# A change to a kernel

A Trainium2 kernel in raw Bass. Each change is traced through the code before it is run; then its result is given, and at the end why.

## The inputs

From the reference program:

~~~python
D_MODEL = 2048
BATCH = 1
SEQ = 256
DEPTH = 1
N_MEM = 256
MLA_HEADS = 16
QK_NOPE_DIM = 128
QK_ROPE_DIM = 64
V_HEAD_DIM = 128
KV_LORA_RANK = 512
QK_HEAD_DIM = QK_NOPE_DIM + QK_ROPE_DIM
SOFTMAX_SCALE = QK_HEAD_DIM ** -0.5
ROPE_THETA = 10000.0
Q_BLOCK = 128
LRU_WIDTH = D_MODEL
LRU_BLOCKS = 16
LRU_BLOCK_DIM = LRU_WIDTH // LRU_BLOCKS
LRU_CONV_WIDTH = 4
LRU_C = 8.0
X_HEADS = 4
X_HEAD_DIM = 128
D_FF = 5632
FFN_CONV_WIDTH = 3
EPS = 1e-6
Q_COLS = MLA_HEADS * QK_HEAD_DIM
IN_SIZES = (Q_COLS, KV_LORA_RANK, QK_ROPE_DIM, LRU_WIDTH, LRU_WIDTH, D_MODEL, D_MODEL)
IN_COLS = sum(IN_SIZES)
IN_SPLIT_IDX = tuple(int(v) for v in np.cumsum(IN_SIZES)[:-1])
kernel_name = "hybrid_mla_rglru_gated_merge_layer"
~~~

The reference program's inputs, by name, type and shape:

~~~text
x: float32 [1, 256, 2048]
mem: float32 [1, 256, 2048]
positions: int32 [1, 256]
g_pre_mix: float32 [1, 2048]
g_post_mix: float32 [1, 2048]
w_in: float32 [1, 2048, 11840]
g_ckv: float32 [1, 512]
w_ukv: float32 [1, 512, 4096]
w_o_mla: float32 [1, 2048, 2048]
w_conv_lru: float32 [1, 4, 2048]
b_conv_lru: float32 [1, 2048]
w_rg: float32 [1, 16, 128, 128]
b_rg: float32 [1, 16, 128]
w_ig: float32 [1, 16, 128, 128]
b_ig: float32 [1, 16, 128]
lru_lambda: float32 [1, 2048]
w_o_lru: float32 [1, 2048, 2048]
w_out: float32 [1, 2048, 2048]
g_pre_x: float32 [1, 2048]
g_post_x: float32 [1, 2048]
g_mem: float32 [1, 2048]
w_cq: float32 [1, 2048, 512]
w_ck: float32 [1, 2048, 512]
w_cv: float32 [1, 2048, 512]
w_co: float32 [1, 512, 2048]
g_pre_ffn: float32 [1, 2048]
g_post_ffn: float32 [1, 2048]
w_up: float32 [1, 2048, 11264]
w_fconv: float32 [1, 3, 11264]
b_fconv: float32 [1, 11264]
w_down: float32 [1, 5632, 2048]
~~~

## The kernel

This version passes the check below. Parts that the changes do not touch are left out, as marked.

~~~python
from contextlib import ExitStack
import concourse.bass as bass
from concourse import mybir
F32 = mybir.dt.float32
F32R = mybir.dt.float32r
I32 = mybir.dt.int32
ALU = mybir.AluOpType
ACT = mybir.ActivationFunctionType
AX = mybir.AxisListType.X
P = 128
D = 2048
T = 256
KT = D // P
HEADS, NOPE, ROPE = 16, 128, 64
QH = NOPE + ROPE
RANK = 512
RT = RANK // P
# ... lines 18 to 24 left out
OFF_CKV = HEADS * QH
OFF_LX = OFF_CKV + RANK + ROPE
# ... lines 27 to 40 left out
G_PRE_MIX, G_POST_MIX, G_PRE_X, G_POST_X, G_MEM, G_PRE_FFN, G_POST_FFN, B_CONV = range(0, 128, 16)
W_CONV, B_RG, B_IG, LAM, G_CKV = 128, 192, 208, 224, 240
# ... lines 43 to 61 left out
    def t(self, i, j):
        return i * self.tiles + self.t0 + j
# ... lines 64 to 67 left out
class Tally:
    def __init__(self, eng, sem):
        self.eng, self.sem, self.n, self.off = eng, sem, 0, 0
    def mark(self, ins):
        ins.then_inc(self.sem, 1)
        self.n += 1
        return ins
    def now(self):
        return self.off + self.n
    def wait(self):
        self.eng.wait_ge(self.sem, self.now())
    def link(self, ins):
        self.mark(ins)
        self.wait()
PH_A = Phase(None, 1, [0] * 7 + [5])
PH_Q0 = Phase(PH_A, 1, [0, 0, 0, 3])
PH_UKV = Phase(PH_Q0, 2, [4] * 4)
PH_Q = Phase(PH_UKV, HEADS // 2 - 1, [0, 0, 0, 3])
# ... lines 86 to 100 left out
def build(nc, a, out):
    def w3(ap):
        return ap.rearrange("(k p) c -> p k c", p=P)
    w_in, w_ukv, w_om, w_ol, w_out = (w3(a[n][0]) for n in ("w_in", "w_ukv", "w_o_mla", "w_o_lru", "w_out"))
# ... lines 105 to 111 left out
    with ExitStack() as ctx:
        def sb(name, shape, dt=F32):
            return ctx.enter_context(nc.sbuf_tensor(name, shape, dt))
        def sem(name):
            return ctx.enter_context(nc.semaphore(name))
        raw = sb("raw", [P, SLOTS, 2048])
        wsp = sb("wsp", [P, SLOTS, 2, 2048], F32R)
        hsp = sb("hsp", [P, KT, 2 * T], F32R)
        asp = sb("asp", [P, KT, 2 * T], F32R)
        big_a = sb("big_a", [P, KT, T])
        big_b = sb("big_b", [P, KT, T])
        scr = sb("scr", [P, 4096])
        cr = sb("cr", [P, 4, T])
# ... lines 125 to 131 stand in the diff
        cur = sb("cur", [P, 512])
        st = sb("st", [P, 96])
        nst = sb("nst", [P, 4, 20])
        ps = ctx.enter_context(nc.psum_tensor("ps", [P, 8, 512], F32))
        def s(c, n=1):
            return scr[:, c * T:(c + n) * T]
        a_tok = big_a[:, :, :].rearrange("p (m k) t -> p m (k t)", m=2)
        b_tok = big_b[:, :, :].rearrange("p (m k) t -> p m (k t)", m=2)
        out_sb = raw[:, 0:2, :]
        x3_tok, y_tok = a_tok, b_tok
# ... lines 142 to 147 stand in the diff
        SQ = [s(10 + j) for j in range(4)]
        PR = [scr[:, 384 * e:384 * e + 384] for e in range(2)]
        PT = [scr[:, 2048 + 384 * e:2048 + 384 * e + 384] for e in range(2)]
        QRAW, QROPE, ROTT = s(11), s(12), s(13)
        QN = [s(14), s(15)]
        VC = scr[:, 768:1280].rearrange("p (m e d) -> p m e d", m=2, e=2)
        KC = [cur[:, e * T:(e + 1) * T] for e in range(2)]
        GW = cur[:, :].rearrange("p (g e j) -> p g e j", g=2, e=2)
        XR, XC, RG, IG = ([s(n), s(n + 1)] for n in (0, 2, 4, 6))
# ... lines 157 to 166 left out
        UR, UC = [s(0), s(1), s(4), s(5)], [s(2), s(3), s(6), s(7)]
        HID = [s(12), s(13)]
        landed = [sem(f"landed{n}") for n in range(SLOTS)]
        hi_done, lo_done, gemm_step = sem("hi_done"), sem("lo_done"), sem("gemm_step")
        cross_done, tile_out = sem("cross_done"), sem("tile_out")
        dve_self, pool_self = sem("dve_self"), sem("pool_self")
        x_in = [sem(f"x_in{n}") for n in range(8)]
        par_in, pos_in, gate_w_in, mem_in, x2_in = (
            sem(n) for n in ("par_in", "pos_in", "gate_w_in", "mem_in", "x2_in"))
# ... lines 176 to 181 stand in the diff
            sem(n) for n in ("ckv_sq", "ckv_sum", "ckv_norm", "ckv_hi", "ckv_lo"))
        var_ready, root_ready = sem("var_ready"), sem("root_ready")
        angle_ready, table_ready = sem("angle_ready"), sem("table_ready")
        rot_done, roped = sem("rot_done"), sem("roped")
        scores_done, neg_max, exps_done, sums_inv, probs_ready, probs_turned, probs_copied, pv_done, o_hi, o_lo = (
            sem(n) for n in ("scores_done", "neg_max", "exps_done", "sums_inv", "probs_ready", "probs_turned",
                             "probs_copied", "pv_done", "o_hi", "o_lo"))
        gate_done = sem("gate_done")
        conv_done, gates_mm, gates_act, lru_t, lru_root, lru_a, lru_scan, y_act, hrg, hrg_hi, hrg_lo = (
            sem(n) for n in ("conv_done", "gates_mm", "gates_act", "lru_t", "lru_root", "lru_a", "lru_scan",
                             "y_act", "hrg", "hrg_hi", "hrg_lo"))
        lru_rc = sem("lru_rc")
        olg_sig, merged_out, m_hi, m_lo = sem("olg_sig"), sem("merged_out"), sem("m_hi"), sem("m_lo")
        mem_sq, mem_scaled, mem_turned, mem_hi, mem_lo = (
            sem(n) for n in ("mem_sq", "mem_scaled", "mem_turned", "mem_hi", "mem_lo"))
        rms_ready = sem("rms_ready")
        g_mix_in, wo_mm, wo_sq, wo_gain = (sem(n) for n in ("g_mix_in", "wo_mm", "wo_sq", "wo_gain"))
        x2_out, x2_sq, x2_scale, x2_turned, x2_hi, x2_lo = (
            sem(n) for n in ("x2_out", "x2_sq", "x2_scale", "x2_turned", "x2_hi", "x2_lo"))
        g_x_in, co_mm, co_sq, co_gain, diag_made = (sem(n) for n in ("g_x_in", "co_mm", "co_sq", "co_gain", "diag_made"))
        x3_turned, x3_hi, x3_lo, x3_out, x3_sq, rr_mm = (
            sem(n) for n in ("x3_turned", "x3_hi", "x3_lo", "x3_out", "x3_sq", "rr_mm"))
        up_ready, up_bias, up_conv, gelu_done, hid_out, hid_hi, hid_lo = (
            sem(n) for n in ("up_ready", "up_bias", "up_conv", "gelu_done", "hid_out", "hid_hi", "hid_lo"))
        dn_done, y_out, g_in = sem("dn_done"), sem("y_out"), sem("g_in")
        fin_sq, fin_out = sem("fin_sq"), sem("fin_out")
# ... lines 208 to 224 left out
        def load_rows(eng, rows):
            eng.wait_ge(prow_zero, 1)
            for tile, at, name in rows:
                src = a[name]
                if name == "w_fconv":
                    for kk in range(3):
                        eng.dma_start(PROW[0:2 * FT, tile + kk, :], src[0, kk].rearrange("(r c) -> r c", c=P)).then_inc(par_in, 16)
                    continue
                if name == "w_conv_lru":
                    src = src[0].rearrange("k (r c) -> (k r) c", c=P)
                elif name in ("b_rg", "b_ig"):
                    src = src[0]
                else:
                    src = src[0].rearrange("(r c) -> r c", c=P)
                n = src.shape[0]
                eng.dma_start(PROW[at:at + n, tile, :], src).then_inc(par_in, 16)
        def xst(h, n):
            at = 64 + 8 * h + 2 * n
# ... lines 243 to 264 left out
        def _(sp):
            def piece(ph, i, c, k, cols, src):
                if not isinstance(i, int) or ph.p(i, c) >= SLOTS:
                    sp.wait_ge(lo_done, ph.p(i, c) - SLOTS + 1)
                slot = (ph.p0 + c) % SLOTS
                dst = raw[:, slot, 0:k * cols].rearrange("p (k c) -> p k c", k=k)
                sp.dma_start(dst, src).then_inc(landed[slot], 16)
# ... lines 272 to 274 left out
            def plain(ph, w, base=0):
                def body(i):
                    for c in range(4):
                        wide(ph, i, c, w, i * 512 + base + (c // 2) * T)
                rounds(sp, ph, body)
            def q_cols(ph, unit0):
                def body(i):
                    for c in range(4):
# ... lines 283 to 294 stand in the diff
                    piece(PH_UKV, i, c, RT, 512, w_ukv[:, :, bass.ds(i * 2048 + c * 512, 512)])
            rounds(sp, PH_UKV, ukv)
            q_cols(PH_Q, 1)
            plain(PH_GM, w_in, OFF_GM)
            plain(PH_OM, w_om)
            def lru(i):
                for c in range(4):
                    wide(PH_LRU, i, c, w_in, i * T + (OFF_LX if c < 2 else OFF_LY))
# ... lines 303 to 327 left out
            sp.wait_ge(lo_done, PIECES)
            sp.dma_start(g_row, a["g_post_ffn"].to_broadcast([P, D])).then_inc(g_in, 16)
            for m in range(2):
                for b in range(4):
                    sp.wait_ge(fin_out, 4 * m + b + 1)
                    cols = slice(b * 512, (b + 1) * 512)
                    sp.dma_start(out_tok[:, m, cols], out_sb[:, m, cols]).then_inc(out_stored, 16)
            sp.wait_ge(out_stored, 128)
        @block.tensor
        def _(pe):
            last_in = {}
            def enter(ph, banks):
                need = max([last_in[b] + 1 for n, b in enumerate(banks)
                            if b in last_in and last_in[b] > ph.t0 + n - len(banks)] or [0])
                if need:
                    pe.wait_ge(tile_out, need)
                for n, b in enumerate(banks):
                    last_in[b] = ph.t_end - len(banks) + n
            def claim(ph, i, j, back=4):
                if not isinstance(i, int) or ph.t(i, j) >= back:
                    pe.wait_ge(tile_out, ph.t(i, j) + 1 - back)
# ... lines 349 to 388 left out
            def wide_unit(ph, i, u, src, between=None, ready=None):
                for c in (2 * u, 2 * u + 1):
                    wide_piece(ph, i, c, src, ready, paced=ready is not None)
                    if between:
                        between(c)
            def plain(ph, src):
                enter(ph, [0, 1, 2, 3])
                def body(i):
# ... lines 397 to 411 stand in the diff
                mm.then_inc(done, 1)
            def turn_x(ks):
                for k in ks:
                    if k % 4 == 0:
# ... lines 416 to 422 stand in the diff
                slot = c % SLOTS
                wv = [wsp[:, slot, part, 0:2 * (RANK + ROPE)].rearrange("p (k c) -> p k c", k=2) for part in range(2)]
                pe.wait_ge(x_lo, 2 * c + 2)
                for j in range(5):
                    for k in range(2):
                        def lhs(part, _, k=k, j=j):
                            at = min(j * P, RANK + ROPE - P)
                            return wv[part][:, k, at:at + P]
                        f, l = c == 0 and k == 0, c == 7 and k == 1
# ... lines 432 to 437 stand in the diff
                    if c == 0:
                        claim(ph, i, n, 3)
                    def lhs(part, k):
                        w = wsp[:, c % SLOTS, part, 0:8 * QH].rearrange("p (k c) -> p k c", k=4)
                        return w[:, k, j * P:(j + 1) * P]
                    feature_tile(ph, i, c, n, j, c % SLOTS, lhs, 4 * c, 4, hsp, c == 0, c == 3, c == 3 or n == 2)
            def ckv_stats():
                pe.wait_ge(ckv_sq, RT)
# ... lines 446 to 453 stand in the diff
            q_piece(PH_Q0, 0, 0)
            ckv_stats()
            for c in range(1, 4):
                q_piece(PH_Q0, 0, c)
            def ukv(i):
                for c in range(4):
                    arrive(PH_UKV, i, c)
                    wv = [wsp[:, c, part, :].rearrange("p (k e c) -> p k e c", k=RT, e=2) for part in range(2)]
# ... lines 462 to 465 left out
                    both = wsp[:, c, :, :].rearrange("p h (k e c) -> p h k e c", k=RT, e=2)
                    for m in range(2):
                        claim(PH_UKV, i, 4 * c + 2 + m)
                        def rhs(k, two):
                            return both[:, :, k, :, P:2 * P] if two else wv[0][:, k, :, P:2 * P]
                        token_tile(PH_UKV, 2 + m, m, rhs, 0, RT, asp, True, True, True)
            pe.wait_ge(ckv_lo, RT)
            enter(PH_UKV, [0, 1, 2, 3])
# ... lines 474 to 495 stand in the diff
                    for b in range(3):
                        mm = pe.transpose(ps[:, 5 + 2 * e, b * P:(b + 1) * P], PR[e][:, b * P:(b + 1) * P], ident[:, :])
                    mm.then_inc(probs_turned, 1)
# ... lines 499 to 506 left out
            pe.wait_ge(tile_out, PH_UKV.t_end)
# ... lines 508 to 517 left out
            pe.wait_ge(o_lo, HEADS // 2)
# ... lines 519 to 536 left out
            def o_lru(i):
                wide_unit(PH_OL, i, 0, hsp)
                pe.wait_ge(hrg_lo, KT)
# ... lines 540 to 551 left out
            for p in range(16):
# ... lines 553 to 555 left out
                if p == 8:
                    pe.wait_ge(mem_lo, KT)
                for k in (2 * (p % 8), 2 * (p % 8) + 1):
                    for m in range(2):
                        if p == 0 and k == 0:
                            pe.wait_ge(tile_out, PH_OL.t_end - 2 + 2 * m)
                        for b in range(2):
                            at = (k % 2) * 1024 + b * 512
# ... lines 564 to 661 left out
            for n, ((f0, fn), up, dn) in enumerate(zip(GROUPS, PH_UP, PH_DN)):
# ... lines 663 to 665 left out
                def up_round(i, first=False, second=False):
                    def x3_ready(k):
                        pe.wait_ge(x3_lo, KT + k + 1)
# ... lines 669 to 675 left out
                    if first:
                        pe.wait_ge(x3_lo, 2 * KT)
# ... lines 678 to 689 left out
                for k in range(fn - 4):
# ... lines 691 to 693 left out
                    for m in (1, 0):
                        if k == 0 and m == 0:
                            pe.wait_ge(tile_out, up.t_end)
# ... lines 697 to 715 left out
                    for b in range(4):
                        for c, k in enumerate(last_ks):
                            mm = dn_mm(c, k, 1, b, False, c == 3)
                        mm.then_inc(dn_done, 1)
# ... lines 720 to 727 stand in the diff
            def hi(ph, i, c):
                p0 = ph.p0 + c
                if isinstance(i, int) and ph.p(i, c) >= PIECES:
                    return
                if c >= SLOTS and c - SLOTS < ph.n:
                    act.wait_ge(gemm_step, ph.g(i, ph.used[c - SLOTS]))
                elif not isinstance(i, int) or ph.g(i, 0) > 0:
# ... lines 735 to 737 left out
                act.activation(wsp[:, p0 % SLOTS, 0, 0:n], raw[:, p0 % SLOTS, 0:n], ACT.Copy).then_inc(hi_done, 1)
            def cross(ph, i, j, slot=None, bank=None, scaled=None):
# ... lines 740 to 742 left out
                if not isinstance(i, int) or ph.t(i, j) >= 3:
                    act.wait_ge(tile_out, ph.t(i, j) - 2)
                if scaled is not None:
                    act.wait_ge(up_ready, scaled)
                act.activation(cr[:, slot, :], ps[:, bank, T:2 * T], ACT.Copy).then_inc(cross_done, 1)
# ... lines 748 to 755 left out
            act.wait_ge(consts_made, 1)
# ... lines 757 to 765 left out
            def x_high(ks):
                for k in ks:
                    act.wait_ge(x_turned, k - k % 2 + 2)
                    act.activation(hsp[:, k, 0:T], ps[:, 5 + k // 2 % 3, (k % 2) * T:(k % 2 + 1) * T], ACT.Copy,
                                   scale=par[:, G_PRE_MIX + k:G_PRE_MIX + k + 1]).then_inc(x_hi, 1)
            x_high(range(6))
            for c in range(8):
# ... lines 773 to 781 stand in the diff
                act.wait_ge(tile_out, j + 1)
# ... lines 783 to 792 stand in the diff
                               scale=par[:, G_CKV + j:G_CKV + j + 1]).then_inc(ckv_hi, 1)
            hi(PH_Q0, 0, 4)
            hi(PH_Q0, 0, 5)
            for n, b in enumerate(Q_ORDER):
                cross(PH_Q0, 0, n, slot=n, bank=b)
            def ukv(i):
                for c in range(4):
                    hi(PH_UKV, i, c + LEAD)
                    for j in range(4):
# ... lines 802 to 807 stand in the diff
                    act.wait_ge(neg_max, u * 2 + e + 1)
                    for q in range(2):
                        n = 2 * e + q
                        blk = PR[e][:, P * q:P * q + P * (q + 1)]
                        act.activation(blk, blk, ACT.Exp, bias=st[:, 12 + n:13 + n],
                                       accum_out=st[:, 16 + n:17 + n]).then_inc(exps_done, 1)
                between(0)
                hi(ph, i, 4)
                for e in range(2):
                    act.wait_ge(probs_turned, u * 2 + e + 1)
                    act.activation(PT[e], ps[:, 5 + 2 * e, 0:384], ACT.Copy).then_inc(probs_copied, 1)
# ... lines 819 to 821 left out
                act.activation(asp[:, bass.ds(u * 2, 2), 0:T], ps[:, 6, :].rearrange("p (e t) -> p e t", e=2),
                               ACT.Copy).then_inc(o_hi, 1)
# ... lines 824 to 828 left out
            def gm_tiles(i, part):
                for e in range(2):
                    cross(PH_GM, i, 2 * part + e)
                for e in range(2):
                    act.wait_ge(tile_out, PH_GM.t(i, 2 * part + e + 1))
# ... lines 834 to 846 left out
            for m in range(2):
                act.activation(scr[:, 2048:4096], b_tok[:, m, :], ACT.Square, accum_out=st[:, m:m + 1]).then_inc(mem_sq, 1)
# ... lines 849 to 851 left out
            def y_gelu(i):
                for e in range(2):
                    act.wait_ge(tile_out, PH_LRU.t(i, 0) + 3 + e)
                    act.activation(YY[e], YY[e], ACT.Gelu_apprx_tanh).then_inc(y_act, 1)
            def y_hi(i):
                for e in range(2):
                    act.wait_ge(hrg, i * 2 + e + 1)
                    act.activation(asp[:, bass.ds(i * 2 + e, 1), 0:T].rearrange("p a t -> p (a t)"), YY[e],
                                   ACT.Copy).then_inc(hrg_hi, 1)
            def lru(i):
# ... lines 862 to 871 left out
                for e in range(2):
                    act.wait_ge(gates_mm, i * 2 + e + 1)
                    for g, (buf, b) in enumerate(((RG, B_RG), (IG, B_IG))):
                        act.activation(buf[e], ps[:, 4 + e, g * T:(g + 1) * T], ACT.Sigmoid,
                                       bias=par[:, bass.ds(i * 2 + b + e, 1)]).then_inc(gates_act, 1)
                for e in range(2):
                    act.wait_ge(gates_act, i * 4 + 2 * e + 2)
                    act.activation(TH[e], RG[e], ACT.Tanh, scale=par[:, bass.ds(i * 2 + LAM + e, 1)]).then_inc(lru_t, 1)
# ... lines 880 to 913 left out
            def mem_high(ks):
                for k in ks:
                    act.wait_ge(mem_turned, k - k % 2 + 2)
                    act.activation(asp[:, k, 0:T], ps[:, 4 + (k // 2) % 4, (k % 2) * T:(k % 2 + 1) * T], ACT.Copy,
                                   scale=par[:, G_MEM + k:G_MEM + k + 1]).then_inc(mem_hi, 1)
# ... lines 919 to 940 left out
            def x2_high(ks):
                for k in ks:
                    act.wait_ge(x2_turned, k - k % 2 + 2)
                    act.activation(hsp[:, k, 0:T], ps[:, 4 + (k // 2) % 4, (k % 2) * T:(k % 2 + 1) * T], ACT.Copy,
                                   scale=par[:, G_PRE_X + k:G_PRE_X + k + 1]).then_inc(x2_hi, 1)
# ... lines 946 to 1004 left out
            def x3_high(m, groups):
                for n in groups:
                    bank, k0, kn = X3_BANKS[m][n]
                    act.wait_ge(x3_turned, 4 * m + n + 1)
                    for k in range(k0, k0 + kn):
                        act.activation(asp[:, k, m * P:(m + 1) * P], ps[:, bank, (k - k0) * P:(k - k0 + 1) * P], ACT.Copy,
                                       scale=par[:, G_PRE_FFN + k:G_PRE_FFN + k + 1]).then_inc(x3_hi, 1)
# ... lines 1012 to 1024 left out
            for n, ((f0, fn), up, dn) in enumerate(zip(GROUPS, PH_UP, PH_DN)):
                def up_round(i, first=False, split=False):
# ... lines 1027 to 1062 left out
                    for e in range(2):
                        act.wait_ge(hid_out, i * 2 + f0 + e + 1)
                        act.activation(hsp[:, bass.ds(i * 2 + e, 1), 0:T].rearrange("p a t -> p (a t)"), HID[e],
                                       ACT.Copy).then_inc(hid_hi, 1)
# ... lines 1067 to 1078 left out
            for m in range(2):
                for b in range(4):
                    act.wait_ge(y_out, 8 * (len(GROUPS) - 1) + 4 * m + b + 1)
                    act.activation(sq_junk[:, b * 512:(b + 1) * 512], y_tok[:, m, b * 512:(b + 1) * 512], ACT.Square,
                                   accum_out=st[:, 40 + 4 * m + b:41 + 4 * m + b]).then_inc(fin_sq, 1)
                root(9 + m, st[:, 4 + m:5 + m], st[:, 2 + m:3 + m])
        @block.vector
        def _(dve):
            own = Tally(dve, dve_self)
            def lo(ph, i, c):
                p0 = ph.p0 + c
                if isinstance(i, int) and ph.p(i, c) >= PIECES:
                    return
                dve.wait_ge(hi_done, ph.p(i, c) + 1)
                n, slot = piece_size(ph, c), p0 % SLOTS
                dve.tensor_tensor(wsp[:, slot, 1, 0:n], raw[:, slot, 0:n], wsp[:, slot, 0, 0:n].bitcast(F32),
                                  ALU.subtract).then_inc(lo_done, 1)
# ... lines 1096 to 1102 left out
            def small_rms(n, src_sem, count):
                dve.wait_ge(src_sem, count)
                dve.tensor_scalar(st[:, 2:4], st[:, 0:2], 1.0 / D, EPS, ALU.mult, ALU.add).then_inc(var_ready, 1)
                dve.wait_ge(root_ready, n)
                newton(st[:, 2:4], st[:, 4:6], st[:, 6:8], st[:, 26:28])
            def newton(v, root_, r0, r):
# ... lines 1109 to 1112 left out
                ins = dve.tensor_tensor(r, r, r0, ALU.mult)
                ins.then_inc(rms_ready, 1)
                rms_n[0] += 1
                dve.wait_ge(rms_ready, rms_n[0])
            rms_n = [0]
            def rms(n, sum_sem, count, bank, width):
                dve.wait_ge(sum_sem, count)
# ... lines 1120 to 1132 stand in the diff
                own.link(dve.tensor_reduce(v, nst[:, norm, 0:8].rearrange("p (m b) -> p m b", m=2)[:, ms, :], AX, ALU.add))
                dve.tensor_scalar(v, v, 1.0 / D, EPS, ALU.mult, ALU.add).then_inc(var_ready, 1)
# ... lines 1135 to 1140 stand in the diff
                    dve.tensor_scalar(x, x, nst[:, 3, 14 + m:15 + m], None, ALU.mult).then_inc(x_scaled, 1)
            def x_low(ks):
                for k in ks:
                    dve.wait_ge(x_hi, k - k % 2 + 2)
                    dve.scalar_tensor_tensor(out=hsp[:, k, T:2 * T], in0=ps[:, 5 + k // 2 % 3, (k % 2) * T:(k % 2 + 1) * T],
# ... lines 1146 to 1174 stand in the diff
                    own.link(dve.tensor_scalar(SIN, COS, 1.0 / (2 * PI), MAGIC, ALU.mult, ALU.add))
                    own.link(dve.tensor_scalar(SIN, SIN, -MAGIC, None, ALU.add))
                    for part in TWO_PI:
                        own.link(dve.scalar_tensor_tensor(out=COS, in0=SIN, scalar=-part, in1=COS, op0=ALU.mult, op1=ALU.add))
                    own.link(dve.tensor_scalar(SIN, COS, 3.1415925, -3.1415925, ALU.min, ALU.max))
                    own.link(dve.scalar_tensor_tensor(out=COS, in0=SIN, scalar=-1.0, in1=SIN, op0=ALU.mult, op1=ALU.max))
                    dve.tensor_scalar(COS, COS, -1.0, PI / 2, ALU.mult, ALU.add).then_inc(angle_ready, 2)
            for j in range(RT):
                add(PH_A, 0, j, CKV[j], slot=(j + 3) % 4, bank=j).then_inc(tile_out, 1)
            dve.wait_ge(cross_done, 5)
# ... lines 1185 to 1198 stand in the diff
            dve.wait_ge(tile_out, 5)
            rotate(1, KR, KRAW)
            for j in range(RT):
                dve.wait_ge(ckv_hi, j + 1)
                dve.scalar_tensor_tensor(out=asp[:, j, T:2 * T], in0=CKV[j], scalar=par[:, G_CKV + j:G_CKV + j + 1],
# ... lines 1204 to 1209 stand in the diff
                         2: [(low, QN[1], high), (high, QRAW, high)]}
                for n, b in enumerate(Q_ORDER):
                    dve.wait_ge(cross_done, ph.t(i, n) + 1)
                    if b == 0:
                        ins = dve.tensor_tensor(QN[0], ps[:, b, 0:T], cr[:, n, :], ALU.add)
                    else:
                        for src, dst, to in moves[b]:
                            ins = dve.tensor_tensor(dst[to, :], ps[src, b, 0:T], cr[src, n, :], ALU.add)
                    ins.then_inc(tile_out, 1)
            q_out(PH_Q0, 0)
            def ukv(i):
                for c in range(4):
                    lo(PH_UKV, i, c + LEAD)
                    for j in range(2):
                        add(PH_UKV, i, 4 * c + j, tile_at(big_a, i * 8 + 2 * c + j)).then_inc(tile_out, 1)
                    for m in range(2):
                        add(PH_UKV, i, 4 * c + 2 + m, b_tok[:, m, bass.ds(i * 1024 + c * T, T)]).then_inc(tile_out, 1)
# ... lines 1227 to 1235 stand in the diff
                    own.link(dve.scalar_tensor_tensor(out=PR[e], in0=ps[:, 3 + e, 0:384], scalar=SCALE, in1=mask[:, :],
                                                      op0=ALU.mult, op1=ALU.add))
                    own.mark(dve.tensor_reduce(st[:, 8 + 2 * e:9 + 2 * e], PR[e][:, 0:P], AX, ALU.max))
                    own.link(dve.tensor_reduce(st[:, 9 + 2 * e:10 + 2 * e], PR[e][:, P:3 * P], AX, ALU.max))
                    dve.tensor_scalar(st[:, 12 + 2 * e:14 + 2 * e], st[:, 8 + 2 * e:10 + 2 * e], -1.0, None,
                                      ALU.mult).then_inc(neg_max, 1)
                for e in range(2):
                    dve.wait_ge(exps_done, u * 4 + 2 * e + 2)
                    dve.reciprocal(st[:, 20 + 2 * e:22 + 2 * e], st[:, 16 + 2 * e:18 + 2 * e]).then_inc(sums_inv, 1)
# ... lines 1245 to 1249 left out
                dve.tensor_tensor(asp[:, bass.ds(u * 2, 2), T:2 * T], ps[:, 6, :].rearrange("p (e t) -> p e t", e=2),
                                  asp[:, bass.ds(u * 2, 2), 0:T].bitcast(F32), ALU.subtract).then_inc(o_lo, 1)
# ... lines 1252 to 1256 left out
            def gm_tiles(i, part):
                for e in range(2):
                    add(PH_GM, i, 2 * part + e, tile_at(big_a, i * 4 + 2 * part + e)).then_inc(tile_out, 1)
# ... lines 1260 to 1266 left out
            for m in range(2):
                dve.tensor_scalar(b_tok[:, m, :], b_tok[:, m, :], st[:, 26 + m:27 + m], None, ALU.mult).then_inc(mem_scaled, 1)
            dve.wait_ge(gate_done, KT)
            n0 = own.n
            def om(i):
                own.n, own.off = n0, i * 4
                for c in range(4):
                    lo(PH_OM, i, c + LEAD)
                    if c % 2:
                        for e in range(2):
                            own.mark(add(PH_OM, i, c - 1 + e, cr[:, c - 1 + e, :]))
                        for e in range(2):
                            dve.wait_ge(dve_self, own.now() - 1 + e)
                            g = tile_at(big_a, i * 4 + c - 1 + e)
                            dve.tensor_tensor(g, g, cr[:, c - 1 + e, :], ALU.mult).then_inc(tile_out, 1)
# ... lines 1282 to 1284 left out
            def lru(i):
# ... lines 1286 to 1289 left out
                for e in range(2):
                    add(ph, i, e, XR[e]).then_inc(tile_out, 1)
                for e in range(2):
                    dve.wait_ge(tile_out, ph.t(i, e) + 1)
                    own.mark(dve.tensor_scalar(XC[e], XR[e], par[:, bass.ds(i * 2 + W_CONV + 48 + e, 1)],
                                               par[:, bass.ds(i * 2 + B_CONV + e, 1)], ALU.mult, ALU.add))
                for d in (1, 2, 3):
                    for e in range(2):
                        dve.wait_ge(dve_self, own.now() - 1 + (e if d == 3 else 0))
                        ins = dve.scalar_tensor_tensor(out=XC[e][:, d:T], in0=XR[e][:, 0:T - d],
                                                       scalar=par[:, bass.ds(i * 2 + W_CONV + 16 * (3 - d) + e, 1)],
                                                       in1=XC[e][:, d:T], op0=ALU.mult, op1=ALU.add)
                        if d == 3:
                            ins.then_inc(conv_done, 1)
# ... lines 1304 to 1445 left out
            def x3_low(m, groups):
                for n in groups:
                    bank, k0, kn = X3_BANKS[m][n]
# ... lines 1449 to 1470 left out
            for n, ((f0, fn), up, dn) in enumerate(zip(GROUPS, PH_UP, PH_DN)):
                n0 = own.n
                def up_round(i, first=False, split=False):
# ... lines 1474 to 1476 left out
                    def unit(v):
# ... lines 1478 to 1480 left out
                        for e in range(2):
                            m = i * 2 + f0 + e + v * FT
                            dve.wait_ge(up_bias, i * 4 + 2 * f0 + 2 * v + e + 1)
                            buf, src = UC[2 * v + e], UR[2 * v + e]
                            own.mark(dve.scalar_tensor_tensor(out=buf[:, 1:T], in0=src[:, 0:T - 1], scalar=col(W_F + P, m),
                                                              in1=buf[:, 1:T], op0=ALU.mult, op1=ALU.add))
                        for e in range(2):
                            m = i * 2 + f0 + e + v * FT
                            dve.wait_ge(dve_self, own.now() - 1 + e)
                            buf, src = UC[2 * v + e], UR[2 * v + e]
# ... lines 1491 to 1526 left out
                base = [own.n]
# ... lines 1528 to 1535 left out
                def dn_y(m, b):
# ... lines 1537 to 1540 left out
                    y, src = y_tok[:, m, b * 512:(b + 1) * 512], ps[:, 4 * m + b, :]
                    if n == 0:
                        dve.tensor_copy(y, src).then_inc(y_out, 1)
                    else:
                        dve.tensor_tensor(y, y, src, ALU.add).then_inc(y_out, 1)
# ... lines 1546 to 1561 left out
            def fin_rms(m):
# ... lines 1563 to 1565 left out
                dve.tensor_scalar(v, st[:, 48 + m:49 + m], 1.0 / D, EPS, ALU.mult, ALU.add).then_inc(var_ready, 1)
# ... lines 1567 to 1584 left out
            fin_rms(1)
            own.wait()
            for b in range(4):
                fin(1, b)
# ... lines 1589 to 1606 stand in the diff
                                         channel_multiplier=1)
                ins.then_inc(mask_made, 1)
            def attention(u):
                if not isinstance(u, int):
                    pool.wait_ge(pv_done, u)
                pool.tensor_copy(cur[:, :].rearrange("p (e t) -> p e t", e=2), big_a[:, bass.ds(u * 2, 2), :]).then_inc(kv_cur, 1)
                pool.tensor_copy(scr[:, 768:1280].rearrange("p (m d) -> p m d", m=2), b_tok[:, :, bass.ds(u * T, T)]).then_inc(kv_cur, 1)
# ... lines 1614 to 1620 left out
            pool.wait_ge(tile_out, PH_UKV.t_end)
# ... lines 1622 to 1647 left out
            def o_lru(i):
                own.n, own.off = n1, i * 2
                for e in range(2):
                    pool.wait_ge(olg_sig, i * 2 + e + 1)
                    pool.wait_ge(tile_out, PH_OL.t(i, 2 + e) + 1)
# ... lines 1653 to 1667 left out
NAMES = ["x", "mem", "positions", "g_pre_mix", "g_post_mix", "w_in", "g_ckv", "w_ukv", "w_o_mla", "w_conv_lru",
         "b_conv_lru", "w_rg", "b_rg", "w_ig", "b_ig", "lru_lambda", "w_o_lru", "w_out", "g_pre_x", "g_post_x",
         "g_mem", "w_cq", "w_ck", "w_cv", "w_co", "g_pre_ffn", "g_post_ffn", "w_up", "w_fconv", "b_fconv", "w_down"]
def kernel(**inputs):
    import numpy as np
    import concourse.bacc as bacc
    from concourse.bass_utils import run_bass_kernel_spmd
# ... lines 1675 to 1681 stand in the diff
    build(nc, aps, out)
    r = run_bass_kernel_spmd(nc, [{f"in_{name}": v for name, v in arrays.items()}], core_ids=[0])
    return r.results[0]["out"]
~~~

## The check

Each version is built for the chip and then run in the instruction-level simulator with its race detector on. The run must end, and the outputs must be finite and agree with the reference within bounds. A version can fail by a data race, a semaphore race, a deadlock, NaN or inf, wrong values, a read of memory that it has not written, or a refusal by the build. The simulator fills memory that was never written with NaN and refuses most reads of bytes that still belong to an earlier tile.

## Change 1, to the kernel above

~~~diff
--- before.py
+++ after.py
@@ -125,7 +125,6 @@
         par = sb("par", [P, 6 * P])
         ident = sb("ident", [P, P])
         ones = sb("ones", [P, P])
-        rotm = sb("rotm", [P, P])
         mask = sb("mask", [P, 3 * P])
         pos_i = sb("pos_i", [P, T], I32)
         invf = sb("invf", [P, 1])
@@ -142,6 +141,7 @@
         g_row, sq_junk = raw[:, 2, :], raw[:, 3, :]
         yg = scr[:, :].rearrange("p (m d) -> p m d", m=2)
         PROW = scr[:, 0:6 * P].rearrange("p (t c) -> p t c", c=P)
+        GROW = scr[:, 6 * P:7 * P]
         CKV = [s(j) for j in range(RT)]
         KRAW, KR, COS, SIN = s(4), s(5), s(6), s(7)
         RV, RS = s(8), s(9)
@@ -176,6 +176,7 @@
         out_stored = sem("out_stored")
         consts_made, prow_zero, mask_made = sem("consts_made"), sem("prow_zero"), sem("mask_made")
         lam_exp, kv_cur = sem("lam_exp"), sem("kv_cur")
+        g_in0, g_turned, g_ready = sem("g_in0"), sem("g_turned"), sem("g_ready")
         par_turned, par_ready = sem("par_turned"), sem("par_ready")
         x_sq, x_scaled, x_turned, x_hi, x_lo = (sem(n) for n in ("x_sq", "x_scaled", "x_turned", "x_hi", "x_lo"))
         ckv_sq, ckv_sum, ckv_norm, ckv_hi, ckv_lo = (
@@ -283,12 +284,19 @@
                         piece(ph, i, c, 4, 2 * QH, w_in[:, 4 * c:4 * c + 4, bass.ds(i * (2 * QH) + unit0 * 2 * QH, 2 * QH)])
                 rounds(sp, ph, body)
             load_x(sp, 0)
-            load_rows(sp, [(2, 0, "w_fconv"), (5, 0, "b_fconv"), (0, G_PRE_MIX, "g_pre_mix"), (0, G_PRE_X, "g_pre_x"),
-                           (0, G_MEM, "g_mem"), (0, G_PRE_FFN, "g_pre_ffn")])
+            sp.wait_ge(prow_zero, 1)
+            sp.dma_start(GROW[0:KT, :], a["g_pre_mix"][0].rearrange("(r c) -> r c", c=P)).then_inc(g_in0, 16)
+            def first_cols(c):
+                piece(PH_A, 0, c, 2, RANK + ROPE, w_in[:, 2 * c:2 * c + 2, OFF_CKV:OFF_LX])
+            first_cols(0)
+            first_cols(1)
+            load_rows(sp, [(0, G_PRE_X, "g_pre_x"), (0, G_MEM, "g_mem"), (0, G_PRE_FFN, "g_pre_ffn"), (0, B_CONV, "b_conv_lru"),
+                           (1, 0, "w_conv_lru"), (1, B_RG - P, "b_rg"), (1, B_IG - P, "b_ig"), (1, LAM - P, "lru_lambda"),
+                           (1, G_CKV - P, "g_ckv"), (2, 0, "w_fconv"), (5, 0, "b_fconv")])
             sp.dma_start(pos_i[:, :], a["positions"].to_broadcast([P, T])).then_inc(pos_in, 16)
             sp.dma_start(invf[:, :], a["inv_freq"]).then_inc(pos_in, 16)
-            for c in range(8):
-                piece(PH_A, 0, c, 2, RANK + ROPE, w_in[:, 2 * c:2 * c + 2, OFF_CKV:OFF_LX])
+            for c in range(2, 8):
+                first_cols(c)
             q_cols(PH_Q0, 0)
             def ukv(i):
                 for c in range(4):
@@ -397,15 +405,13 @@
                     for u in range(2):
                         wide_unit(ph, i, u, src)
                 rounds(pe, ph, body)
-            pe.wait_ge(consts_made, 4)
+            pe.wait_ge(consts_made, 2)
             def warm(count):
                 for _ in range(count):
                     pe.transpose(ps[:, 7, 0:P], ident[:, :], ident[:, :])
-            warm(28)
-            pe.wait_ge(par_in, 16 * 14)
-            for n in range(6):
-                mm = pe.transpose(ps[:, 4 + n // 4, (n % 4) * P:(n % 4 + 1) * P], PROW[:, n, :], ident[:, :])
-                mm.then_inc(par_turned, 1)
+            warm(24)
+            pe.wait_ge(g_in0, 16)
+            pe.transpose(ps[:, 4, 0:P], GROW, ident[:, :]).then_inc(g_turned, 1)
             def turn(src_tok, k, bank, col, done):
                 for m in range(2):
                     mm = pe.transpose(ps[:, bank, col + m * P:col + (m + 1) * P], src_tok[:, m, k * P:(k + 1) * P], ident[:, :])
@@ -416,7 +422,7 @@
                         pe.wait_ge(x_scaled, k // 2 + 2)
                     turn(a_tok, k, 5 + k // 2 % 3, (k % 2) * T, x_turned)
             warm(16)
-            pe.wait_ge(par_ready, 2)
+            pe.wait_ge(g_ready, 1)
             turn_x(range(6))
             for c in range(8):
                 arrive(PH_A, 0, c)
@@ -432,6 +438,12 @@
                         feature_tile(PH_A, 0, c, j, j, slot, lhs, 2 * c + k, 1, hsp, f, l, l or (c < 7 and j == 4 and k == 1))
                 if c < 5:
                     turn_x((2 * c + 6, 2 * c + 7))
+                if c == 6:
+                    pe.wait_ge(par_in, 16 * 13)
+                    pe.wait_ge(x_lo, KT)
+                    for n in range(6):
+                        mm = pe.transpose(ps[:, 5 + n // 4, (n % 4) * P:(n % 4 + 1) * P], PROW[:, n, :], ident[:, :])
+                    mm.then_inc(par_turned, 1)
             def q_piece(ph, i, c):
                 arrive(ph, i, c)
                 for n, j in enumerate(Q_ORDER):
@@ -446,8 +458,6 @@
                 for j in range(RT):
                     mm = pe.matmul(ps[:, 5, 0:T], ones[:, :], SQ[j], start=(j == 0), stop=(j == RT - 1))
                 mm.then_inc(ckv_sum, 1)
-                pe.wait_ge(tile_out, 5)
-                pe.matmul(ps[:, 6, 0:T], rotm[:, :], KRAW, start=True, stop=True).then_inc(rot_done, 1)
             for j in range(5):
                 last_in[j] = j
             enter(PH_Q0, Q_ORDER)
@@ -474,22 +484,27 @@
             rounds(pe, PH_UKV, ukv)
             def attention(u, between):
                 between(0)
-                pe.wait_ge(tile_out, PH_Q.t(u, 0) - 1)
-                pe.wait_ge(roped, u + 1)
-                if not isinstance(u, int) or u:
-                    pe.wait_ge(o_lo, u)
-                pe.matmul(ps[:, 6, 0:T], rotm[:, :], QRAW, start=True, stop=True).then_inc(rot_done, 1)
                 between(1)
                 pe.wait_ge(roped, u + 2)
                 pe.wait_ge(kv_cur, u * 2 + 2)
-                for e in range(2):
-                    rope = slice(64 * e, 64 * e + 64)
-                    for q in range(2):
-                        kn = P * (q + 1)
-                        o = ps[:, 3 + e, P * q:P * q + kn]
-                        pe.matmul(o, QN[e][:, q * P:(q + 1) * P], KC[e][:, 0:kn], start=True, stop=False)
-                        mm = pe.matmul(o, QROPE[rope, q * P:(q + 1) * P], KR[rope, 0:kn], start=False, stop=True)
-                    mm.then_inc(scores_done, 1)
+                def score_out(e, q):
+                    return ps[:, 3 + e, P * q:P * q + P * (q + 1)]
+                def nope(e, q):
+                    return pe.matmul(score_out(e, q), QN[e][:, q * P:(q + 1) * P], KC[e][:, 0:P * (q + 1)],
+                                     start=(q == 0), stop=(q == 1))
+                def rope(e, q):
+                    rows = slice(64 * e, 64 * e + 64)
+                    pe.matmul(score_out(e, q), QROPE[rows, q * P:(q + 1) * P], KR[rows, 0:P * (q + 1)],
+                              start=(q == 1), stop=(q == 0))
+                for e in range(2):
+                    nope(e, 0)
+                for q in range(2):
+                    for e in range(2):
+                        rope(e, q)
+                for e in range(2):
+                    nope(e, 1).then_inc(scores_done, 1)
+                if not isinstance(u, int) or u:
+                    pe.wait_ge(o_lo, u)
                 between(2)
                 for e in range(2):
                     pe.wait_ge(probs_ready, u * 4 + 2 * e + 2)
@@ -720,8 +735,6 @@
         @block.scalar
         def _(act):
             load_x(act, 1)
-            load_rows(act, [(0, B_CONV, "b_conv_lru"), (1, 0, "w_conv_lru"), (1, B_RG - P, "b_rg"), (1, B_IG - P, "b_ig"),
-                            (1, LAM - P, "lru_lambda"), (1, G_CKV - P, "g_ckv")])
             def root(n, out_, in_, scale=1.0):
                 act.wait_ge(var_ready, n)
                 act.activation(out_, in_, ACT.Sqrt, scale=scale).then_inc(root_ready, 1)
@@ -773,9 +786,6 @@
                 hi(PH_A, 0, c + LEAD)
                 if c < 5:
                     x_high((2 * c + 6, 2 * c + 7))
-                if c == 5:
-                    act.wait_ge(par_ready, 4)
-                    act.activation(st[:, 48:64], st[:, 32:48], ACT.Exp, scale=-1.0).then_inc(lam_exp, 1)
             for j in range(5):
                 cross(PH_A, 0, j, slot=(j + 3) % 4, bank=j)
             for j in range(RT):
@@ -783,10 +793,18 @@
                 act.activation(SQ[j], CKV[j], ACT.Square).then_inc(ckv_sq, 1)
             hi(PH_Q0, 0, 2)
             root(2, RS, RV)
+            def half_turn(src):
+                for at in (0, 64):
+                    for to, frm in ((at, at + 32), (at + 32, at)):
+                        act.activation(ROTT[to:to + 32, :], src[frm:frm + 32, :], ACT.Copy).then_inc(rot_done, 1)
+            act.wait_ge(tile_out, 5)
+            half_turn(KRAW)
             hi(PH_Q0, 0, 3)
             act.wait_ge(angle_ready, 2)
             act.activation(SIN, SIN, ACT.Sin).then_inc(table_ready, 1)
             act.activation(COS, COS, ACT.Sin).then_inc(table_ready, 1)
+            act.wait_ge(par_ready, 4)
+            act.activation(st[:, 48:64], st[:, 32:48], ACT.Exp, scale=-1.0).then_inc(lam_exp, 1)
             for j in range(RT):
                 act.wait_ge(ckv_norm, j + 1)
                 act.activation(asp[:, j, 0:T], CKV[j], ACT.Copy,
@@ -802,6 +820,9 @@
                         cross(PH_UKV, i, 4 * c + j)
             rounds(act, PH_UKV, ukv)
             def attention(u, ph, i, between):
+                act.wait_ge(roped, u + 1)
+                act.wait_ge(tile_out, PH_Q.t(u, 0) - 1)
+                half_turn(QRAW)
                 hi(ph, i, 2)
                 hi(ph, i, 3)
                 for e in range(2):
@@ -1120,13 +1141,6 @@
                 dve.tensor_scalar(RV, ps[:, bank, 0:T], 1.0 / width, EPS, ALU.mult, ALU.add).then_inc(var_ready, 1)
                 dve.wait_ge(root_ready, n)
                 newton(RV, RS, RT0, RR)
-            dve.wait_ge(par_turned, 6)
-            dve.tensor_copy(par[:, 0:4 * P], ps[:, 4, :]).then_inc(par_ready, 1)
-            dve.tensor_copy(par[:, 4 * P:6 * P], ps[:, 5, 0:2 * P]).then_inc(par_ready, 1)
-            dve.wait_ge(par_ready, 2)
-            lam = par[:, LAM:LAM + KT]
-            dve.scalar_tensor_tensor(out=st[:, 32:48], in0=lam, scalar=-1.0, in1=lam, op0=ALU.mult, op1=ALU.max).then_inc(par_ready, 1)
-            dve.tensor_scalar(lam, lam, -4.0, 0.0, ALU.mult, ALU.max).then_inc(par_ready, 1)
             def tok_rms(n, norm, ms, sq_sem, count):
                 v, root_, r0, r = (nst[:, norm, at + ms.start:at + ms.stop] for at in (8, 10, 12, 14))
                 dve.wait_ge(sq_sem, count)
@@ -1135,6 +1149,8 @@
                 dve.wait_ge(root_ready, n)
                 newton(v, root_, r0, r)
             tok_rms(1, 3, slice(0, 2), x_sq, 8)
+            dve.wait_ge(g_turned, 1)
+            dve.tensor_copy(par[:, 0:KT], ps[:, 4, 0:KT]).then_inc(g_ready, 1)
             def x_scale(b):
                 for m in range(2):
                     x = a_tok[:, m, quarter(b)]
@@ -1146,29 +1162,19 @@
                                              scalar=par[:, G_PRE_MIX + k:G_PRE_MIX + k + 1], in1=hsp[:, k, 0:T].bitcast(F32),
                                              op0=ALU.mult, op1=ALU.subtract).then_inc(x_lo, 1)
             x_scale(0)
+            lo(PH_A, 0, 0)
+            x_low(range(2))
             x_scale(1)
-            lo(PH_A, 0, 0)
-            x_low(range(6))
+            x_low(range(2, 4))
             lo(PH_A, 0, 1)
-            x_scale(2)
-            x_scale(3)
+            x_low(range(4, 6))
             for c in range(8):
+                if c < 2:
+                    x_scale(2 + c)
                 lo(PH_A, 0, c + LEAD)
                 if c < 5:
                     x_low((2 * c + 6, 2 * c + 7))
-                if c == 6:
-                    e_, s_, s2, p_ = st[:, 48:64], st[:, 32:48], st[:, 64:80], st[:, 80:96]
-                    dve.wait_ge(lam_exp, 1)
-                    own.link(dve.tensor_scalar(s_, e_, 2.0, None, ALU.add))
-                    own.link(dve.reciprocal(s_, s_))
-                    own.link(dve.tensor_tensor(s_, s_, e_, ALU.mult))
-                    own.link(dve.tensor_tensor(s2, s_, s_, ALU.mult))
-                    own.link(dve.tensor_scalar(p_, s2, 1.0 / 17, None, ALU.mult))
-                    for n in (15, 13, 11, 9, 7, 5, 3):
-                        own.link(dve.scalar_tensor_tensor(out=p_, in0=p_, scalar=1.0 / n, in1=s2, op0=ALU.add, op1=ALU.mult))
-                    own.link(dve.scalar_tensor_tensor(out=p_, in0=p_, scalar=1.0, in1=s_, op0=ALU.add, op1=ALU.mult))
-                    own.link(dve.scalar_tensor_tensor(out=lam, in0=p_, scalar=8.0, in1=lam, op0=ALU.mult, op1=ALU.add))
-                if c == 3:
+                if c == 5:
                     dve.wait_ge(pos_in, 32)
                     own.link(dve.tensor_copy(COS, pos_i[:, :]))
                     own.link(dve.tensor_scalar(COS, COS, invf[:, 0:1], None, ALU.mult))
@@ -1185,14 +1191,21 @@
             for to in (0, 64):
                 ins = dve.tensor_tensor(KRAW[to:to + 64, :], ps[64:P, 4, 0:T], cr[64:P, 3, :], ALU.add)
             ins.then_inc(tile_out, 1)
+            dve.wait_ge(par_turned, 1)
+            dve.tensor_copy(par[:, KT:4 * P], ps[:, 5, KT:4 * P]).then_inc(par_ready, 1)
+            dve.tensor_copy(par[:, 4 * P:6 * P], ps[:, 6, 0:2 * P]).then_inc(par_ready, 1)
+            dve.wait_ge(par_ready, 2)
+            lam = par[:, LAM:LAM + KT]
+            dve.scalar_tensor_tensor(out=st[:, 32:48], in0=lam, scalar=-1.0, in1=lam, op0=ALU.mult, op1=ALU.max).then_inc(par_ready, 1)
+            dve.tensor_scalar(lam, lam, -4.0, 0.0, ALU.mult, ALU.max).then_inc(par_ready, 1)
             lo(PH_Q0, 0, 2)
             rms(2, ckv_sum, 1, 5, RANK)
             for j in range(RT):
                 dve.tensor_tensor(CKV[j], CKV[j], RR, ALU.mult).then_inc(ckv_norm, 1)
             lo(PH_Q0, 0, 3)
             def rotate(n, dst, src):
-                dve.wait_ge(rot_done, n)
-                own.link(dve.tensor_tensor(ROTT, ps[:, 6, 0:T], SIN, ALU.mult))
+                dve.wait_ge(rot_done, 4 * n)
+                own.link(dve.tensor_tensor(ROTT, ROTT, SIN, ALU.mult))
                 own.link(dve.tensor_tensor(dst, src, COS, ALU.mult))
                 dve.tensor_tensor(dst, dst, ROTT, ALU.add).then_inc(roped, 1)
             dve.wait_ge(table_ready, 2)
@@ -1204,6 +1217,17 @@
                                          in1=asp[:, j, 0:T].bitcast(F32), op0=ALU.mult, op1=ALU.subtract).then_inc(ckv_lo, 1)
             lo(PH_Q0, 0, 4)
             lo(PH_Q0, 0, 5)
+            e_, s_, s2, p_ = st[:, 48:64], st[:, 32:48], st[:, 64:80], st[:, 80:96]
+            dve.wait_ge(lam_exp, 1)
+            own.link(dve.tensor_scalar(s_, e_, 2.0, None, ALU.add))
+            own.link(dve.reciprocal(s_, s_))
+            own.link(dve.tensor_tensor(s_, s_, e_, ALU.mult))
+            own.link(dve.tensor_tensor(s2, s_, s_, ALU.mult))
+            own.link(dve.tensor_scalar(p_, s2, 1.0 / 17, None, ALU.mult))
+            for n in (15, 13, 11, 9, 7, 5, 3):
+                own.link(dve.scalar_tensor_tensor(out=p_, in0=p_, scalar=1.0 / n, in1=s2, op0=ALU.add, op1=ALU.mult))
+            own.link(dve.scalar_tensor_tensor(out=p_, in0=p_, scalar=1.0, in1=s_, op0=ALU.add, op1=ALU.mult))
+            own.link(dve.scalar_tensor_tensor(out=lam, in0=p_, scalar=8.0, in1=lam, op0=ALU.mult, op1=ALU.add))
             def q_out(ph, i):
                 low, high = slice(0, 64), slice(64, P)
                 moves = {1: [(low, QRAW, low), (high, QN[1], low)],
@@ -1227,9 +1251,8 @@
             rounds(dve, PH_UKV, ukv)
             def attention(u, ph, i, between, per=0):
                 own.off = u * per
+                rotate(u + 2, QROPE, QRAW)
                 lo(ph, i, 2)
-                dve.wait_ge(tile_out, PH_Q.t(u, 0) - 1)
-                rotate(u + 2, QROPE, QRAW)
                 lo(ph, i, 3)
                 for e in range(2):
                     dve.wait_ge(scores_done, u * 2 + e + 1)
@@ -1589,18 +1612,12 @@
         @block.gpsimd
         def _(pool):
             own = Tally(pool, pool_self)
-            pool.memset(scr[:, 0:6 * P], 0.0).then_inc(prow_zero, 1)
+            pool.memset(scr[:, 0:7 * P], 0.0).then_inc(prow_zero, 1)
             own.mark(pool.memset(ident[:, :], 0.0))
-            own.mark(pool.memset(rotm[:, :], 0.0))
             own.link(pool.memset(mask[:, :], 0.0))
             pool.memset(ones[:, :], 1.0).then_inc(consts_made, 1)
             pool.affine_select(out=ident[:, :], in_=ident[:, :], compare_op=ALU.not_equal, fill=1.0, base=0,
                                pattern=[[-1, P]], channel_multiplier=1).then_inc(consts_made, 1)
-            rv = rotm[:, :].rearrange("p (g h j) -> p g h j", g=2, h=2)
-            for h, fill in ((0, -1.0), (1, 1.0)):
-                ins = pool.affine_select(out=rv[:, :, h, :], in_=rv[:, :, h, :], compare_op=ALU.not_equal, fill=fill,
-                                         base=-32 if h == 0 else 0, pattern=[[-64, 2], [-1, 32]], channel_multiplier=1)
-                ins.then_inc(consts_made, 1)
             for q in range(2):
                 blk = mask[:, 2 * q * P:(2 * q + 1) * P]
                 ins = pool.affine_select(out=blk, in_=blk, compare_op=ALU.is_ge, fill=NEG, base=0, pattern=[[-1, P]],
@@ -1675,7 +1692,8 @@
     nc = bacc.Bacc("TRN2", target_bir_lowering=False, num_devices=1, dynamic_dma_scratch_size=1024)
     arrays = {name: np.ascontiguousarray(inputs[name]) for name in NAMES}
     freq = np.float32(10000.0) ** (-np.arange(0, ROPE, 2, dtype=np.float32) / np.float32(ROPE))
-    arrays["inv_freq"] = np.tile(freq.astype(np.float32), 4).reshape(P, 1)
+    freq = freq.astype(np.float32)
+    arrays["inv_freq"] = np.concatenate([-freq, freq, -freq, freq]).reshape(P, 1)
     aps = {name: nc.dram_tensor(f"in_{name}", v.shape, mybir.dt.from_np(v.dtype), kind="ExternalInput").ap()
            for name, v in arrays.items()}
     out = nc.dram_tensor("out", (1, T, D), F32, kind="ExternalOutput").ap()
~~~

### Trace

1. The diff in order.
- `rotm` is removed. `GROW = scr[:, 768:896]` and the semaphores `g_in0`, `g_turned`, `g_ready` are added.
- SP: the `g_pre_mix` row goes to `GROW`, pieces 0 and 1 load earlier, and all parameter rows now load on SP.
- PE start: `consts_made` 2, and one transpose of `GROW` into bank 4. The six `PROW` transposes move to c == 6, into banks 5 and 6, with one `par_turned`.
- `ckv_stats` loses the wait on tile_out 5 and the rotation matmul.
- PE attention: no rotation matmul, reordered score matmuls, `o_lo` waited on later.
- ACT: `half_turn` writes `ROTT` and increments `rot_done` by 4. The lambda Exp moves.
- DVE: `par` is copied in two stages, x_scale/x_low are reordered, the lambda block moves, and `rotate` reads `ROTT`.
- Pool: the memset covers 7·P columns and `rotm` is gone. Host: `inv_freq` is signed.

2. Gain row. The memset of scr 0:896 increments `prow_zero`, SP waits for it, 16 rows land, PE waits `g_in0` 16, and all of `GROW` has been written. DVE waits `g_turned`, copies columns 0:16 and increments `g_ready`. PE waits for that before `turn_x`, so every x_hi/x_low reader of G_PRE_MIX follows. Bank 4 is free for the KRAW tile.

3. Row counts. Five gains and biases at width 16 or less (g_pre_x, g_mem, g_pre_ffn, b_conv, g_ckv), w_conv, b_rg, b_ig and lambda make 9; w_fconv adds 3 and b_fconv 1, total 13 = `16 * 13`. Tile 0 rows 0:16 are zeros now, and the copy starts at KT, so G_PRE_MIX survives. `consts_made` 2 needs both the ones memset and the ident select.

4. Can the new DVE order deadlock? x_scale(0) gives x_scaled 2, PE turns k = 0..3, and x_low(0,1) needs only x_hi 2. x_scale(1) gives 4, which k = 4 needs. Trip c = 0 scales to 6 before k = 8 is turned after c = 1, and trip c = 1 scales to 8 before k = 12. PE needs x_lo 2 for c = 0, already given. At c = 6 it needs x_lo 16; the last x_low pair is in trip c = 4. No cycle.

5. PROW bytes. scr 0:768 is CKV[0..2], and GROW lies in CKV[3]. DVE writes CKV only after cross tiles, which wait on the end of PE's GEMM, later than c == 6 on the in-order PE. The helper's exact wait is left out, but `cross` of a tile needs its finished product. Nothing suspicious remains.

6. Rotation. `ROTT` = s(13) is also SQ[3]. Could `half_turn(KRAW)` overwrite SQ[3] before PE reads it? ACT's `root(2, RS, RV)` comes first and waits var_ready 2, which DVE raises after ckv_sum 1, raised by the matmuls that read SQ. Closed. For units, ACT waits `roped >= u + 1`, so the previous `ROTT` reader has finished. rot_done reaches 4(u+2), matching `4 * n`. With u = 0 that is 8 and with u = 7 it is 36. The 32-row blocks swap, and the signs -,+ of `inv_freq` reach SIN, with cosine even: x0·cos - x1·sin and x1·cos + x0·sin. Values agree.

7. Score groups. Bank 3: nope(0,0) starts columns 0:128 and rope(0,0) closes them. rope(0,1) starts 128:384, clearing the bank's bits, but the first group is complete. nope(0,1) adds. Bank 4 is the same. Rope row tiles 0 and 64 write different banks, so the row-tile collision described in the Trainium skill's PSUM page does not arise. PE waits roped u+2 and kv_cur before all reads.

8. Who orders bank 5 between its old and new uses? PE writes the parameter transposes: `ps[:, 5 + n // 4, ...]` at c == 6, after x_lo 16, so the x readers of banks 5 and 6 are done. DVE reads them with `dve.tensor_copy(par[:, KT:4 * P], ps[:, 5, KT:4 * P])`. That copy is issued after the four CKV adds (tile_out 4), after cross_done 5, after the KRAW adds (tile_out 5), and after par_turned 1.

9. The next PE writer of bank 5 is `pe.matmul(ps[:, 5, 0:T], ones[:, :], SQ[j], start=(j == 0), ...)` in `ckv_stats`. Which wait puts it after the copy?
- `pe.wait_ge(ckv_sq, RT)`: ACT squares wait `tile_out` j + 1, at most 4. DVE passes 4 before the copy.
- `q_piece(PH_Q0, 0, 0)` comes before it. Claims: t0 = 5, tiles 5, 6, 7 with back 3 give tile_out 3, 4, 5. The greatest, 5, comes from the KRAW add, which DVE issues just before the par copy.
- `enter(PH_Q0, Q_ORDER)`: last_in[b] = b for b in 0..2, against 2 + n, so need is 0.
- `arrive` for piece 8 concerns operand arrival. The lo split of piece 8 is issued by DVE at trip c = 6, since LEAD is 2 (the first lo after the loop is PH_Q0 piece 2). That is also before the copy.
- PE has no wait on `par_ready`. ACT waits `par_ready` 4 only after its squares and after root(2), so nothing passes through ckv_sq.

10. Is there an order in the other direction, through DVE? DVE waits ckv_sum only in rms(2), after both par copies. That orders DVE after PE's write, never PE's write after DVE's read. The read covers columns 16:512 and the write 0:256 of all partitions, so bytes 16:256 overlap, and the whole bank is shared. If PE is first, G_PRE_X and the other columns up to 255 become sums of squares. A third q tile separates claim 5 from `ckv_stats`, which is duration and not a semaphore. The Trainium skill's PSUM page asks that a bank be semaphore-guarded, because the hardware neither stalls nor arbitrates.

11. Before this diff, the par copy preceded x scaling and was ordered by `par_ready` 2 on PE. That wait became `g_ready` 1, which covers only bank 4. The removed block took the protection along. Bank 6 has no similar trouble at once: its rotation matmul is gone.

12. Remaining places. The lambda Exp waits par_ready 4, and the polynomial waits lam_exp 1 and links each step. G_CKV readers on ACT come after par_ready 4. DVE's `rotate` at the start of attention gets QRAW through rot_done, and QROPE's earlier PE reads are covered by scores_done of the previous unit. PE's later `o_lo` wait still precedes the work after the scores.

13. Weighing: values probably come out right on the usual timing, since the copy is short and the q tile is long. The bank 5 read by DVE and the write by PE in `ckv_stats` have no ordering path, and a detector that follows semaphores should report them. The forecast is a data race on PSUM bank 5.

Verdict before the run: it fails with a data race (chance of passing: 17 in 100).

### Result

The version failed with a data race.

~~~text
PsumBankConflict: PSUM bank conflict (core 0): PE WRITE(ps) and the earlier DVE READ(ps) both use PSUM bank 5, partitions 0-31, and nothing orders them: the earlier instruction is DVE instruction #59 and engine PE is only synchronized with DVE instructions through #58.
Prior Instruction I-7802 : DVE TensorCopy wait:S[par_turned]>=1 out=[dt.float32@par_set+16:[[768, 128], [1, 496]]] in=[dt.float32@ps_set+2576:[[4096, 128], [1, 496]]]  update:S[par_ready]++1
Current Instruction I-1000 :  PE Matmult wait:S[ckv_sq]>=4 out=[dt.float32@ps_set+2560:[[4096, 128], [1, 256]]] in=[dt.float32@scr_set+2560:[[4096, 128], [1, 256]], dt.float32@ones_set:[[128, 128], [1, 128]]] start_tensor_calc=True stop_tensor_calc=False tile_size=(128, 128) tile_position=(0, 0) 
~~~

## Trying a fix

Steps 8 to 11 found this fault. The DVE TensorCopy (I-7802, #59) is step 8's par copy reading bank 5; the PE Matmult (I-1000) is step 9's first `ckv_stats` product, whose `ckv_sq` wait orders it only through DVE #58.

~~~diff
--- before.py
+++ after.py
@@ -455,4 +455,5 @@
                     feature_tile(ph, i, c, n, j, c % SLOTS, lhs, 4 * c, 4, hsp, c == 0, c == 3, c == 3 or n == 2)
             def ckv_stats():
+                pe.wait_ge(par_ready, 2)
                 pe.wait_ge(ckv_sq, RT)
                 for j in range(RT):
~~~

`par_ready` 2 needs both par copies, so the products follow the reads of banks 5 and 6. The increments 3 and 4 come after DVE's own wait for 2, so the count is not racy. DVE reaches the copies without needing `ckv_sum`, and `par_turned` is raised at c == 6, so no cycle appears. What remains is a second fault in the reworked rotation or score code, which this stop may have hidden; none is visible in the printed lines. Chance of passing: 87 in 100.

The patched version passed the check.

The run confirms that with `par_ready` 2 before the sums no race is reported; it was not run on a chip. The wait cures the fault and keeps the change, giving up the overlap of the sums with the two copies, of which only the first reads bank 5. The clause "whose `ckv_sq` wait orders it only through DVE #58" is false: that wait carries `tile_out` 4; the third q claim carries 5, hence #58. The code shows no other place to mend.

## Why change 1 failed

The rule that decides the case is to guard PSUM by bank and quadrant, from the Trainium skill's PSUM page; disjoint columns would not have been enough. Before the change, `pe.wait_ge(par_ready, 2)` ahead of `turn_x` put every later PE write after both parameter copies. By that page an overlap on the chip raises `PSUM_COLLISION` and can give wrong reads; an early PE write would also replace parameters before they are copied. How often a chip would meet either is not run.

The trace in hindsight. Steps 9 and 10 decided it, and their argument about order holds: the greatest claim, `tile_out` 5, is raised just before the par copy, and `ckv_sum` gives order only from PE to DVE.

One wording in step 10 is false: "bytes 16:256 overlap" should say columns 16:256, which in fp32 are bytes 64 to 1023 of the bank; the conclusion does not change. Recounted: 9 + 3 + 1 = 13 row loads, claims 3, 4, 5, and `rot_done` 8 to 36.

Step 5 rested on a left-out `cross` line, and step 9 on the unprinted `arrive` and `LEAD`; the first result settles the doubt about `arrive`, since PE had seen nothing beyond #58. The patched version passes with the new rotation and score order of steps 6 and 7 in place, so the check found no second fault there. Step 13's remark that values probably come out right is a guess, not run.

To carry over. When an early PSUM evacuation is moved later and its wait is replaced by a narrower one, find the next access by another engine, here a TensorE write, to each bank and quadrant it reads. Check that some wait at or before that access, directly or through other engines, can be met only once the evacuating copy is done; a wait met by the instruction just before the copy is not enough.
